# A change to a kernel

A Trainium2 kernel in raw Bass. Each change is traced through the code before it is run; then its result is given, and at the end why.

## The inputs

From the reference program:

~~~python
D_MODEL = 1024
BATCH = 1
SEQ = 128
DEPTH = 2
DEC_BATCH = 1
DEC_SEQ = 256
PAST_LEN = 128
GRID_W = 64
CHUNK = 128
Q_BLOCK = 128
EPS = 1e-6
H_SSD = 8
P_SSD = 64
D_SSD = H_SSD * P_SSD
G_SSD = 2
N_SSD = 64
CONV_W = 5
CONV_DIM = D_SSD + 2 * G_SSD * N_SSD
SSD_PROJ = D_SSD + CONV_DIM + 2 * H_SSD
H_RET = 4
DK_RET = 64
DV_RET = 64
D_RET = H_RET * DV_RET
RET_PROJ = 2 * H_RET * DK_RET + 2 * H_RET * DV_RET
H_MLA = 4
Q_RANK = 256
KV_RANK = 128
NOPE_DIM = 64
ROPE_DIM = 32
V_DIM = 64
D_MLA = H_MLA * V_DIM
MLA_PROJ = Q_RANK + KV_RANK + ROPE_DIM
ROPE_BASE = 10000.0
D_MIX = D_SSD + D_RET + D_MLA
D_IN = SSD_PROJ + RET_PROJ + MLA_PROJ
D_FF = -(-8 * D_MODEL // (3 * 256)) * 256
kernel_name = 'hybrid_ssd_retention_mla_diffusion_step'
~~~

The reference program's inputs, by name, type and shape:

~~~text
x_prompt: float32 [1, 128, 1024]
x_sample: float32 [1, 256, 1024]
c: float32 [1, 1024]
state_ssd: float32 [1, 2, 2, 8, 64, 64]
state_ret: float32 [1, 2, 2, 4, 64, 64]
cache_mla_ckv: float32 [1, 2, 128, 128]
cache_mla_krope: float32 [1, 2, 128, 32]
c_ctx: float32 [1024]
w_ada: float32 [2, 1024, 6144]
b_ada: float32 [2, 6144]
norm1_w: float32 [2, 1024]
w_in: float32 [2, 1024, 2736]
ssd_conv_w: float32 [2, 5, 768]
ssd_conv_b: float32 [2, 768]
ssd_dt_bias: float32 [2, 2, 8]
ssd_A_log: float32 [2, 2, 8]
ssd_D: float32 [2, 8]
ssd_norm_w: float32 [2, 512]
ret_decay_logit: float32 [2, 2, 4]
ret_gn_w: float32 [2, 256]
mla_q_norm_w: float32 [2, 256]
mla_w_uq: float32 [2, 256, 384]
mla_kv_norm_w: float32 [2, 128]
mla_w_ukv: float32 [2, 128, 512]
w_out: float32 [2, 1024, 1024]
norm2_w: float32 [2, 1024]
ffn_w1: float32 [2, 1024, 5632]
ffn_w2: float32 [2, 2816, 1024]
final_norm_w: float32 [1024]
~~~

## The kernel

This version passes the check below. Parts that the changes do not touch are left out, as marked.

~~~python
from contextlib import ExitStack
import numpy as np
import concourse.bass as bass
from concourse import mybir
F32 = mybir.dt.float32
F32R = mybir.dt.float32r
BF16 = mybir.dt.bfloat16
ALU = mybir.AluOpType
ACT = mybir.ActivationFunctionType
AX_X = mybir.AxisListType.X
P = 128
D = 1024
KD = D // P
DEPTH = 2
CTX, LAT = 128, 256
T = CTX + LAT
NCH = T // P
EPS = 1e-6
HS, HSG, NS = 8, 4, 64
HR, HM = 4, 4
RANKQ, RANKKV, ROPE, NOPE = 256, 128, 32, 64
DFF = 2816
KF = DFF // P
# ... lines 24 to 30 left out
BLK = KD * 2 * P
N_WIN, N_WOUT, N_F1, N_F2 = 11, 4, KF, 2 * KD
KW2 = KD // 2
F2BLK = KH2 * P
NB = N_WIN + N_WOUT + N_F1 + N_F2
TB = T + 2
FFN = N_WIN + N_WOUT
DOWN = FFN + N_F1
PART_TILES = 8
# ... lines 40 to 51 left out
(C_N2, C_CW, C_CB, C_SN, C_GN, C_QN, C_KN, C_DSK, C_DTB, C_ALOG, C_LGB, C_LGC, C_H0S, C_H0R, C_CKV, C_KR,
 C_UQ, C_UKV, SMALLW) = columns(KD, CONVW * 6, 6, 4, 2, 2, 1, 4, 16, 16, 8, 4, 512, 256, P, P, 768, 512)
(K_ID, K_ONE, K_EPS, K_BADA, K_FN, K_COND, K_N1, K_SUM, EARLY) = columns(P, P, 1, DEPTH * 48, KD, 2 * KD, DEPTH * KD, 2)
(K_U, K_L, K_SU, K_SL, K_BD, K_PF, K_PB, K_IP, K_IB, K_COS, K_SIN, K_PERM, K_PC, K_SEL, CONSTW) = \
    [EARLY + w for w in columns(*[P] * 9, LAT, LAT, NOPE + ROPE, 2, HS)]
# ... lines 57 to 63 stand in the diff
def program(nc, x_d, const_d, small_d, win_d, wdt_d, wout_d, wf1_d, wf2_d, wada0_d, wada_d, y_d, sssd_d, sret_d, ckv_d, kr_d):
    with ExitStack() as ctx:
        def sb(name, shape, dt=F32, stack=ctx):
            return stack.enter_context(nc.sbuf_tensor(name, shape, dt))
# ... lines 68 to 84 left out
        w_used = sem("w_used")
# ... lines 86 to 110 left out
        cc_ready = sem("cc_ready")
# ... lines 112 to 117 left out
        gsq_ready = sem("gsq_ready")
        ms_ready = sem("ms_ready")
        ln_ready = sem("ln_ready")
        y0_ready = sem("y0_ready")
        rstd_ready = sem("rstd_ready")
# ... lines 123 to 125 left out
        u_raw = sem("u_raw")
        u_ready = sem("u_ready")
# ... lines 128 to 148 left out
        qsc_ready = sem("qsc_ready")
# ... lines 150 to 153 left out
        ssd_y = sem("ssd_y")
        gates_ready = sem("gates_ready")
        ssd_gated = sem("ssd_gated")
# ... lines 157 to 159 left out
        kv_ready = sem("kv_ready")
        rvt_ready = sem("rvt_ready")
        rst_ps = sem("rst_ps")
        ret_state = sem("ret_state")
        rscore_ps = sem("rscore_ps")
        rprob_ready = sem("rprob_ready")
        qr_ready = sem("qr_ready")
        ry_ps = sem("ry_ps")
        ry_taken = sem("ry_taken")
        mu_ps = sem("mu_ps")
        centred = sem("centred")
        qn_ready = sem("qn_ready")
        ck_ready = sem("ck_ready")
        krot_ps = sem("krot_ps")
        kr_ready = sem("kr_ready")
        kh_rope = sem("kh_rope")
        q_ps = sem("q_ps")
        q_taken = sem("q_taken")
        rot_ps = sem("rot_ps")
        q_ready = sem("q_ready")
# ... lines 180 to 190 left out
        mix_src = sem("mix_src")
# ... lines 192 to 198 left out
        hid_lo_ready = sem("hid_lo_ready")
        y_ready = sem("y_ready")
        dve_step = sem("dve_step")
# ... lines 202 to 207 stand in the diff
        whi, wlo = sb("whi", [P, 2, BLK], F32R), sb("wlo", [P, 2, BLK], F32R)
        dthi, dtlo = sb("dthi", [P, P], F32R), sb("dtlo", [P, P], F32R)
        adas = sb("adas", [P, 4, BLK // 2])
        small = sb("small", [P, SMALLW])
# ... lines 212 to 217 left out
        nv, ny, nt = (sb(n, [P, 2, T]) for n in ("nv", "ny", "nt"))
# ... lines 219 to 222 left out
        ps = ctx.enter_context(nc.psum_tensor("ps", [P, 8, 512], F32))
# ... lines 224 to 231 left out
        with ExitStack() as region:
# ... lines 233 to 243 left out
            late = sb("late", [P, 512], F32, region)[:]
# ... lines 245 to 250 left out
            with ExitStack() as part:
# ... lines 252 to 255 left out
                stm = sb("stm", [P, 2, 2, P], F32, part)
                with ExitStack() as edge:
                    ec = sb("ec", [P, 2, HSG, P], F32, edge)
                    cstack = sb("cstack", [P, 2, LAT], F32, edge)
                gsq = sb("gsq", [P, 4, T], F32, part)
# ... lines 261 to 266 stand in the diff
            kvt, qr = xt, (ew[:, :, 0:2, :], stm)
            rp = ew[:, :, 2:4, :]
            vtr = [stm[:, b].rearrange("p g i -> p (g i)") for b in range(2)]
            ry, ry2 = (xt[:].rearrange("p c n -> p (c n)")[:, b * 2 * T:(b + 1) * 2 * T]
                       .rearrange("p (m t) -> p m t", m=2) for b in range(2))
            with ExitStack() as part:
                kh = sb("kh", [P, HM, 512], F32, part)
                sb("attention_gap", [P, 6 * CONVT + NCH * 512 - HM * 512], F32, part)
# ... lines 275 to 281 stand in the diff
                mix_b2 = sb("mix_b2", [P, 2, T], F32R, part)
            mix_t = [(h_hi[:, k, 0:T], h_lo[:, k, 0:T]) for k in range(KW2)] + [
                (mix_b[:, k, :], mix_b[:, KW2 + k, :] if k < 2 else mix_b2[:, k - 2, :])
                for k in range(KW2)]
# ... lines 286 to 290 left out
        def cc(k, n=P):
            return const[:, k:k + n]
        def sc(k, n=1):
            return small[:, k:k + n]
# ... lines 295 to 298 left out
        ident, ones = cc(K_ID), cc(K_ONE)
        tri = (cc(K_U), cc(K_L))
        after = (cc(K_SL), cc(K_SU))
        eps = cc(K_EPS, 1)
        STATE_JOBS = ((0, 0), (0, 1), (1, 0), (2, 1))
# ... lines 304 to 310 left out
        def _(sp):
            def load_ada(p, k, w=1):
                for half in range(w):
                    b = k * w + half
                    sp.wait_ge(ada_used, p * KD + b + 1)
                    sp.dma_start(adas[:, b % 4, :], wada_d[(p - 2) * KD + b]).then_inc(ada_in[b % 4], 16)
            def load_w(L, n, src, width=BLK, i=0, per=0):
                j = slot(L, n)
                sp.wait_ge(w_split, i * per + (L * NB + n + 1))
                sp.dma_start(stage[:, j, 0:width], src).then_inc(stage_in[j], 16)
            def load_dt(L):
                if L:
                    sp.wait_ge(hid_lo_ready, L * KF)
                sp.dma_start(dt_stage, wdt_d[L]).then_inc(dt_in, 16)
            def load_win(L, n):
                load_w(L, n, win_d[L * N_WIN + n])
            sp.dma_start(const[:, 0:EARLY], const_d[:, 0:EARLY]).then_inc(const_in, 16)
            sp.dma_start(x[:, 0:KD // 2, :], x_d[:, 0:KD // 2, :]).then_inc(x_in0, 16)
            for L in range(DEPTH):
# ... lines 330 to 332 left out
                if L == 0:
                    sp.wait_ge(ada0_in[4], 16)
                    sp.dma_start(small[:], small_d[0]).then_inc(small_in, 16)
                    sp.wait_ge(ada0_in[6], 16)
                    sp.dma_start(const[:, EARLY:CONSTW], const_d[:, EARLY:CONSTW]).then_inc(rest_in, 16)
                for k in ADA_BESIDE[0]:
                    load_ada(L * 6 + 2, k)
                for n in range(2, N_WIN):
# ... lines 341 to 343 left out
                    if n == 7:
                        sp.wait_ge(ssd_state, L * 3 + 1)
                        sp.dma_start(sssd_d[L], sout[:].rearrange("p a b -> p (a b)")).then_inc(stored, 16)
# ... lines 347 to 350 left out
                sp.wait_ge(ret_state, L * 4 + 2)
                sp.dma_start(sret_d[L], rout[:]).then_inc(stored, 16)
                sp.wait_ge(ck_ready, L * 3 + 3)
                sp.dma_start(ckv_d[L], ck[:, 0:CTX]).then_inc(stored, 16)
                sp.dma_start(kr_d[L], u[KR0:KR0 + ROPE, U_KR, 0:CTX]).then_inc(stored, 16)
# ... lines 356 to 362 left out
                if L + 1 < DEPTH:
                    sp.wait_ge(fact2, L * 2 + 2)
                    sp.dma_start(small[:], small_d[L + 1]).then_inc(small_in, 16)
                with sp.Fori(1, L * 2 + (N_F1 // 2 - 4)) as i:
# ... lines 367 to 373 stand in the diff
                with sp.Fori(0, N_F2 // 2) as i:
                    for j in range(2):
                        load_w(L, DOWN + j, wf2_d[L * N_F2 + i * 2 + j], F2BLK, i, 2)
            for k in range(0, KD, 2):
                sp.wait_ge(y_ready, k + 2)
                sp.dma_start(y_d[:, k:k + 2, :], sq[:, k:k + 2, :]).then_inc(stored, 16)
            sp.wait_ge(stored, 16 * (4 * DEPTH + KD // 2))
        @block.tensor
        def _(pe):
            mm, tp = nc.tensor.matmul, nc.tensor.transpose
# ... lines 384 to 392 left out
            def w_ready(L, n, i=0, per=0):
                pe.wait_ge(w_split, i * per + (L * NB + n + 3))
            def wide_block(L, n, b, i=0, width=TB):
# ... lines 396 to 399 left out
                last.then_inc(w_used, 1)
            def ada_block(p, k, w=1):
                for half in range(w):
                    b = k * w + half
                    pe.wait_ge(ada_in[b % 4], p * 32 + 16 * (b // 4) - 48)
                    for j in range(4):
                        last = mm(ps[j * CW:(j + 1) * CW, 4, half * 256:half * 256 + 256], cond[:, k, :],
                                  adas[:, b % 4, j * 256:(j + 1) * 256], start=(b == 0), stop=(b == w * KD - 1))
                    last.then_inc(ada_used, 1)
# ... lines 409 to 413 left out
            def sum_squares(summed, total, squared, newest):
# ... lines 415 to 417 left out
                mm(ps[:, 7, 0:T], ones, newest, start=False, stop=True).then_inc(ms_ready, 1)
            pe.sem_inc(w_used, 2)
# ... lines 420 to 488 left out
            for L in range(DEPTH):
# ... lines 490 to 529 left out
                pe.wait_ge(u_raw if L else u_ready, 4)
# ... lines 531 to 550 left out
                for c in range(NCH):
                    for g in range(2):
# ... lines 553 to 561 left out
                        for hh in range(HSG):
                            h = g * HSG + hh
                            for d in range(2):
                                i0 = (2 * c + d) * P
                                last = mm(ps[:, 5 + d, hh * P:hh * P + P], sel[:, h:h + 1].to_broadcast([P, P]),
                                          cumt[:, i0:i0 + P], start=True, stop=True)
                        last.then_inc(row_ps, 1)
                        win_block(L, 5 + q)
                        if q == 5:
                            pe.wait_ge(seg_ready, L * 6 + 6)
                            pe.wait_ge(ec_ready, L * 8 + 8)
                            pe.wait_ge(stm_ready, L * 12 + 12)
                            pe.wait_ge(u_ready, L * N_WIN + 6)
                            for cr in range(NCH):
                                for t in range(4):
# ... lines 577 to 580 left out
                        if g == 0 and c:
                            pe.wait_ge(ssd_y, L * 3 + c)
# ... lines 583 to 585 left out
                        for pair in range(2):
                            heads = (2 * pair, 2 * pair + 1)
                            outs = [ps[o:o + 64, 4, (2 * g + pair) * P:(2 * g + pair) * P + P] for o in (0, 64)]
                            for hh, out in zip(heads, outs):
                                h = g * HSG + hh
                                last = mm(out, xt[:, c, h * 64:h * 64 + 64], ew[:, q % 2, hh, :], start=True, stop=(c == 0))
                            if c:
                                for hh, out in zip(heads, outs):
# ... lines 594 to 619 stand in the diff
                        rows = slice((r % 2) * 64, (r % 2) * 64 + 64)
# ... lines 621 to 631 stand in the diff
                    for m in range(2):
                        outs = [(2 * m + o, ps[o * 64:o * 64 + 64, m, c * P:c * P + P]) for o in range(2)]
                        for r, out in outs:
                            last = mm(out, kvt[:, c, 256 + r * 64:320 + r * 64], rp[:, r % 2, r // 2, :], start=True,
                                      stop=(c == 0))
                        if c:
                            for r, out in outs:
                                last = mm(out, enter_r[c - 1][:, r * 64:r * 64 + 64], qr[c - 1][:, r // 2, r % 2, :], start=False, stop=True)
# ... lines 640 to 681 stand in the diff
                    if kt >= 2:
# ... lines 683 to 694 stand in the diff
                        w_ready(L, n)
                    for k in range(KW2):
                        last = split_mm(ps[:, b, 0:T], wtile(slot(L, n), (m % 4) * KW2 + k), mix_t[half * KW2 + k], k, KW2)
                    last.then_inc(w_used if m % 4 == 3 else wo_ps, 1)
                def keys(c):
                    return (0, 1) if c == 0 else (CTX, 3)
                for i in range(NATT + 3):
                    if i == 2:
                        ada_turn(L * TURNS + 2, 2)
                    if i < NATT:
                        c, h = ATT[i]
                        k0, nk = keys(c)
# ... lines 707 to 719 left out
                    if 0 <= i - 3:
                        a = i - 3
                        c, h = ATT[a]
# ... lines 723 to 728 stand in the diff
                        last.then_inc(my_ps, 1)
                    if 0 <= i - 3 < KD:
                        m = i - 3
                        if m == 0:
                            pe.wait_ge(mix_ready, L * KD + KW2)
# ... lines 734 to 737 left out
                def wout_part(m, k0, k1):
# ... lines 739 to 741 left out
                    if k1 == KW2:
                        last.then_inc(w_used if m % 4 == 3 else wo_ps, 1)
# ... lines 744 to 766 left out
                last.then_inc(w_used, 1)
# ... lines 768 to 804 left out
        def _(act):
# ... lines 806 to 815 left out
            def rstd(val, src, width, inv):
                act.wait_ge(ms_ready, val)
                act.wait_ge(rstd_ready, val)
                y = ny[:, 0:width, :]
                f(y, src, ACT.Ln, bias=eps, scale=inv).then_inc(ln_ready, 1)
                act.wait_ge(ln_ready, val)
                f(y, y, ACT.Exp, scale=-0.5).then_inc(y0_ready, 1)
# ... lines 823 to 863 left out
            for L in range(DEPTH):
# ... lines 865 to 894 left out
                def first_taps(t):
                    act.wait_ge(u_ready, L * N_WIN + t // 2 + 1)
                    for a in (t, t + 1):
                        f(v[:, a, :], upad[:, a, 0:CONVT], ACT.Copy, scale=sc(C_CW + a)).then_inc(tap_ready, 1)
# ... lines 899 to 907 left out
                f(expa[:], sc(C_ALOG, 16), ACT.Exp).then_inc(exps_ready, 1)
                act.wait_ge(abs_ready, L + 1)
                f(sps[:], spp[:], ACT.Exp, scale=-1.0).then_inc(exps_ready, 1)
# ... lines 911 to 918 left out
                f(cum[:].rearrange("p d c h -> p (d c h)"), ps[:, 5, 0:48], ACT.Copy).then_inc(cum_ready, 1)
                f(tedt[:].rearrange("p d c h -> p (d c h)"), ps[:, 5, 48:96], ACT.Exp).then_inc(cum_ready, 1)
                f(cd[:], ps[:, 5, 96:96 + HS], ACT.Exp).then_inc(cum_ready, 1)
                act.wait_ge(cumt_ps, L + 1)
                f(cumt[:], cum_rows, ACT.Copy).then_inc(cumt_hi, 1)
# ... lines 924 to 928 left out
                for c in range(NCH):
                    act.wait_ge(tr_ps, L * 4 + c + 1)
                    f(xt[:, c, :], ps[:, (6, 7, 0)[c], :], ACT.Copy).then_inc(tr_ready, 1)
# ... lines 932 to 935 left out
                for g in range(2):
                    rows = slice(g * 64, g * 64 + 64)
                    for half in range(2):
                        f(cstack[half * 64:half * 64 + 64, g, :], v[rows, 5, CS[1]:CS[1] + LAT], ACT.Copy).then_inc(cc_ready, 1)
                act.wait_ge(tr_ps, L * 4 + 4)
                f(bt[:].rearrange("p c n -> p (c n)"), ps[:, 5, P:P + T], ACT.Copy).then_inc(tr_ready, 1)
                for c in range(NCH):
                    for g in range(2):
                        q = 2 * c + g
                        if c:
                            act.wait_ge(row_ps, L * 6 + q + 1)
                            act.wait_ge(y_ps, L * 6 + q)
                            for d in range(2):
                                half = slice(d * 64, d * 64 + 64)
                                f(ec[half, g].rearrange("p h i -> p (h i)"), ps[half, 5 + d, :], ACT.Exp).then_inc(ec_ready, 1)
                        split_next(4 + q)
                        act.wait_ge(seg_ready, L * 6 + q + 1)
                        w = ew[:, q % 2].rearrange("p h i -> p (h i)")
# ... lines 954 to 959 stand in the diff
                            win_out(10)
# ... lines 961 to 966 stand in the diff
                                for r in range(HR):
                                    f(rmt[d][:, r % 2, r // 2, :], cc((K_PF, K_PB)[d]), ACT.Exp,
                                      scale=lg[:, d * HR + r:d * HR + r + 1])
                                for m in range(2):
                                    f(rq[d][:, m, :], cc((K_IP, K_IB)[d]), ACT.Exp,
                                      scale=lg[:, 8 + 2 * m + d:9 + 2 * m + d])
                                f(ter[:, d, :], lg[:, d * HR:d * HR + HR], ACT.Exp, scale=cc(K_PC + d, 1))
                            for d, half in enumerate(halves):
                                last = f(cdr[half], lg[half, d * HR:d * HR + HR], ACT.Exp, scale=float(P))
                            last.then_inc(rexp_ready, 1)
                act.wait_ge(u_ready, L * N_WIN + N_WIN)
# ... lines 978 to 1012 stand in the diff
                        act.wait_ge(max_ready, L * NATT + i + 1)
                        if i >= 2:
                            act.wait_ge(pt_ps, L * NATT + i - 1)
                        f(pr[:, i % 2, 0:nk * P], ps[:, i % 2, 0:nk * P], ACT.Exp, bias=att[:, 1, i:i + 1], scale=SCALE,
                          accum_out=att[:, 2, i:i + 1]).then_inc(p_exp, 1)
                    if i >= 2:
# ... lines 1019 to 1023 left out
                        f(pt[:, a % 2, 0:nk * P], ps[:, 2 + a % 2, 0:nk * P], ACT.Copy).then_inc(pt_ready, 1)
# ... lines 1025 to 1037 left out
                for k in range(KD):
                    act.wait_ge(x_ready, L * 24 + k + 2 + KD)
                    scaled_high(k, 32)
                    square(k)
# ... lines 1042 to 1048 stand in the diff
                        ffn_tile(L, i, j, BLK)
                for j in range(2):
                    ffn_tile(L, N_F1 // 2 - 1, j, F2BLK)
                def down_square(t):
# ... lines 1053 to 1057 left out
                    f(nv[:, t % 2, :], x[:, t, :], ACT.Square).then_inc(sq_ready, 1)
                use_exp_and_ln()
                if L + 1 < DEPTH:
                    act.wait_ge(fact1, 2)
                    act.wait_ge(w_used, L * NB + DOWN + 2)
# ... lines 1063 to 1074 left out
        def _(dve):
            steps = [0]
            tt, ts, stt = nc.vector.tensor_tensor, nc.vector.tensor_scalar, nc.vector.scalar_tensor_tensor
            def step(ins):
                steps[0] += 1
                ins.then_inc(dve_step, 1)
                dve.wait_ge(dve_step, steps[0])
            def split_lo(L, n, width=BLK, i=0, per=0):
                g = L * NB + n
                dve.wait_ge(w_hi, i * per + (g + 1))
                tt(wlo[:, g % 2, 0:width], stage[:, g % 2, 0:width], whi[:, g % 2, 0:width].bitcast(F32), ALU.subtract)\
                    .then_inc(w_split, 1)
            def split_dt(L):
                dve.wait_ge(dt_hi, L + 1)
                tt(dtlo[:], dt_stage, dthi[:].bitcast(F32), ALU.subtract).then_inc(dt_split, 1)
# ... lines 1090 to 1092 left out
            def ada_mod(turn, p, w=1, bank=4):
                dve.wait_ge(ada_tr, turn + 1)
                for half in range(w):
                    for st in range(2):
                        t0 = (p + half) * PART_TILES
# ... lines 1098 to 1102 left out
            def rstd(val, src, width, inv):
                n, y, t = nv[:, 0:width, :], ny[:, 0:width, :], nt[:, 0:width, :]
                dve.wait_ge(ln_ready, val)
                ts(n, src, -0.5 * inv, -0.5 * EPS, ALU.mult, ALU.add)
                dve.wait_ge(y0_ready, val)
                step(tt(t, y, y, ALU.mult))
                step(tt(t, t, n, ALU.mult))
                stt(n, t, 1.5, y, ALU.add, ALU.mult).then_inc(rstd_ready, 1)
                dve.wait_ge(rstd_ready, val + 1)
# ... lines 1112 to 1122 left out
            def mix_low(L, k, src):
                dve.wait_ge(mix_hi, L * KD + k + 1)
                tt(mix_t[k][1], src, mix_t[k][0].bitcast(F32), ALU.subtract).then_inc(mix_ready, 1)
# ... lines 1126 to 1137 left out
            def mixer_gates(L):
                dve.wait_ge(mod_ready, L * TURNS + 3)
                nc.vector.tensor_copy(modl[:, 16:24, :], mod[:, base(L, 16), :]).then_inc(gate1_ready, 1)
                dve.wait_ge(gate1_ready, L + 1)
# ... lines 1142 to 1196 left out
            for L in range(DEPTH):
# ... lines 1198 to 1307 left out
                for c in range(NCH):
                    for g in range(2):
# ... lines 1310 to 1340 left out
                        if q == 1:
# ... lines 1342 to 1346 left out
                            tt(rm, rmt[0], rmt[1], ALU.add).then_inc(rmat_ready, 1)
                            ts(ter[:], ter[:], 0.125, None, ALU.mult).then_inc(rmat_ready, 1)
# ... lines 1349 to 1357 left out
                def ret_end(s):
                    c, d = STATE_JOBS[s]
                    dve.wait_ge(rst_ps, L * 4 + s + 1)
# ... lines 1361 to 1363 left out
                    else:
                        last = tt(enter_r[1 - d][half], enter_r[1 - d][half], ps[half, 5 + s % 2, 0:256], ALU.add)
                    last.then_inc(ret_state, 1)
                def ret_probs(c):
                    dve.wait_ge(rscore_ps, L * 3 + c + 1)
                    if c:
# ... lines 1370 to 1377 stand in the diff
                    z = u[:, U_Z:U_Z + 4, t0:t1]
                    tt(z, z, v[:, 0:4, c0:c0 + t1 - t0], ALU.mult).then_inc(ssd_gated, 1)
                ret_end(2)
# ... lines 1381 to 1420 stand in the diff
                        dve.wait_ge(q_ready, L * 2 + hp)
                    q = qh[rrow, 2 * hp:2 * hp + 2, CTX:T]
# ... lines 1423 to 1428 stand in the diff
                        m = i - 1
                        dve.wait_ge(gates_ready, L * 2 + 2)
                        step(stt(ry[:, m, :], ry[:, m, :], sc(C_GN + m), nv[:, m, :], ALU.mult, ALU.mult))
                        tt(ry[:, m, :], ry[:, m, :], u[:, U_G + m, :], ALU.mult).then_inc(mix_src, 1)
# ... lines 1433 to 1436 left out
                    if i < NATT:
# ... lines 1438 to 1440 left out
                        ts(att[:, 1, i:i + 1], att[:, 0, i:i + 1], -SCALE, None, ALU.mult).then_inc(max_ready, 1)
                    if i >= 1:
# ... lines 1443 to 1447 left out
                        ts(w, w, att[:, 3, a:a + 1], None, ALU.mult).then_inc(p_ready, 1)
# ... lines 1449 to 1459 left out
                for m in range(KD):
# ... lines 1461 to 1464 left out
                        scaled_low(L * 16 + KD + m, m - 1, 32)
                    if m == 5:
# ... lines 1467 to 1473 stand in the diff
                    shifted_from(j, 2 * j)
                    tt(t[:], ps[:, 2 * j:2 * j + 2, 0:T], over(nv[:, 0, :], 2), ALU.mult).then_inc(up_raw, 1)
                    split_lo(L, FFN + j + 2, width, i, 2)
                    dve.wait_ge(silu_ready, L * N_F1 + i * 2 + (j + 1))
                    for st, t0, t1 in streams:
# ... lines 1479 to 1496 left out
                if L + 1 < DEPTH:
                    dve.wait_ge(mod_ready, (L + 1) * TURNS + 2)
                    nc.vector.tensor_copy(modl[:, 0:8, :], mod[:, base(L + 1, 0), :]).then_inc(fact1, 1)
                    stt(modl[:, 8:16, :], mod[:, base(L + 1, 8), :], 1.0, spread(cc(K_N1 + (L + 1) * KD, KD), 2, [P, KD]),
                        ALU.add, ALU.mult).then_inc(fact1, 1)
                for j in range(2):
                    ffn_tile(N_F1 // 2 - 1, j, F2BLK)
                for t in range(KD):
# ... lines 1505 to 1510 left out
                    dve.wait_ge(w_used, L * NB + DOWN + 2 * t + 1 + 3)
# ... lines 1512 to 1518 left out
            for k in range(KD):
                stt(sq[:, k, :], x[:, k, :], cc(K_FN + k, 1), nv[:, 0, :], ALU.mult, ALU.mult).then_inc(y_ready, 1)
        @block.gpsimd
        def _(pool):
            g = nc.gpsimd
            dtv = dts[:, 0:48].rearrange("p (c d h) -> p c d h", c=NCH, d=2)
            for L in range(DEPTH):
                pool.wait_ge(abs_ready, L + 1)
                g.tensor_copy(late, small[:, C_H0S:C_H0S + 512]).then_inc(h0_copied, 1)
# ... lines 1528 to 1620 left out
def kernel(x_prompt, x_sample, c, state_ssd, state_ret, cache_mla_ckv, cache_mla_krope, c_ctx, w_ada, b_ada, norm1_w,
# ... lines 1622 to 1628 left out
    def tiles(a):
# ... lines 1630 to 1661 left out
    small = cat([
# ... lines 1663 to 1668 left out
        arr(mla_w_ukv).reshape(n, P, HM, 2, 64).transpose(0, 1, 3, 2, 4).reshape(n, P, 512)], axis=2)
# ... lines 1670 to 1691 left out
~~~

## The check

Each version is built for the chip and then run in the instruction-level simulator with its race detector on. The run must end, and the outputs must be finite and agree with the reference within bounds. A version can fail by a data race, a semaphore race, a deadlock, NaN or inf, wrong values, a read of memory that it has not written, or a refusal by the build. The simulator fills memory that was never written with NaN and refuses most reads of bytes that still belong to an earlier tile.

## Change 1, to the kernel above

~~~diff
--- before.py
+++ after.py
@@ -57,7 +57,7 @@
 U_RQ, U_RK, U_RV, U_MQ, U_CKV, U_KR, U_Z, U_G = 0, 2, 4, 6, 8, 9, 10, 14
 KR0 = NOPE
 CUMR = (0, 64, 96)
-RSTD = 6
+RSTD = 5
 SUMS = KD - 2
 ATT = [(c, h) for c in range(NCH) for h in range(HM)]
 NATT = len(ATT)
@@ -202,6 +202,8 @@
         stored = sem("stored")
         stage_in, ada_in = (stage_in0, stage_in1), (ada_in0, ada_in1, ada_in2, ada_in3)
         x = sb("x", [P, KD, T])
+        with ExitStack() as place:
+            sq_b, sq_c = (sb(n, [P, KD, TB], F32, place)[:, KW2:KD, 0:T] for n in ("sq_b", "sq_c"))
         h_hi, h_lo = sb("h_hi", [P, KD, TB], F32R), sb("h_lo", [P, KD, TB], F32R)
         shifted = sb("shifted", [P, 2, 2, 2])
         stage = sb("stage", [P, 2, BLK])
@@ -261,6 +263,7 @@
                 cumt = sb("cumt", [P, 2 * T], BF16, part)
                 vte = [a[:, d].rearrange("p h i -> p (h i)") for a in (ew, amat) for d in range(2)]
             lat = slice(LATC + 2, LATC + 2 + LAT)
+            rt = late.rearrange("p (a t) -> p a t", a=2)
             rmt = [upad[:, 2 * d:2 * d + 2, lat].rearrange("p o (m i) -> p o m i", m=2) for d in range(2)]
             rm = upad[:, 4:6, lat].rearrange("p o (m i) -> p o m i", m=2)
             rq = [upad[:, 2 * d:2 * d + 2, 2:2 + CTX] for d in range(2)]
@@ -275,7 +278,7 @@
                 ck = sb("ck", [P, 512], F32, part)
                 kr = sb("kr", [P, 512], F32, part)
                 vm = sb("vm", [P, 4, 256], F32, part)
-                rt = sb("rt", [P, 2, LAT], F32, part)
+                sb("rotation_gap", [P, 2, LAT], F32, part)
                 qh = sb("qh", [P, HM, T], F32, part)
             with ExitStack() as part:
                 sb("mix_gap", [P, 6 * CONVT + 2 * T], F32, part)
@@ -367,7 +370,7 @@
                     load_up(i)
                 for t in range(3 - 2 * L):
                     load_up(t + L * 2 + N_F1 // 2 - 4)
-                    sp.wait_ge(rstd_ready, L * RSTD + 7)
+                    sp.wait_ge(rstd_ready, L * RSTD + 6)
                     for k in range(KD):
                         load_ada(t + L * 6 + 5, k)
                 load_up(N_F1 // 2 - 1)
@@ -594,26 +597,18 @@
                                     s0 = (g * HSG + hh) * 64
                                     last = mm(out, enter[c - 1][:, s0:s0 + 64], ec[:, g, hh, :], start=False, stop=True)
                         last.then_inc(y_ps, 1)
-                def mean_square(n, tiles):
-                    pe.wait_ge(gsq_ready, L * 4 + n)
-                    for m, src in enumerate(tiles):
-                        last = mm(ps[:, 7, 0:T], ones, src, start=(m == 0), stop=(m == len(tiles) - 1))
-                    last.then_inc(ms_ready, 1)
-                for s, (c, d) in enumerate(STATE_JOBS):
-                    pe.wait_ge(kv_ready, L * 3 + max(c + 1, min(s + 1, 2)))
-                    pe.wait_ge(rvt_ready, L * 4 + s + 1)
-                    if s >= 2:
-                        pe.wait_ge(ret_state, L * 4 + s - 1)
-                    for r in range(HR):
-                        last = mm(ps[d * 64:d * 64 + 64, 5 + s % 2, r * 64:r * 64 + 64],
-                                  kvt[:, c, r * 64:r * 64 + 64], vtr[s % 2][:, r * 64:r * 64 + 64], start=True, stop=True)
-                    last.then_inc(rst_ps, 1)
-                pe.wait_ge(ssd_y, L * 3 + 3)
-                ada_block(L * 6 + 3, 0, 2)
-                ada_block(L * 6 + 3, 1, 2)
-                pe.wait_ge(ret_state, L * 4 + 4)
-                pe.wait_ge(u_ready, L * N_WIN + N_WIN)
-                for c in range(NCH):
+                def ret_states(jobs):
+                    for s in jobs:
+                        c, d = STATE_JOBS[s]
+                        pe.wait_ge(kv_ready, L * 3 + max(c + 1, min(s + 1, 2)))
+                        pe.wait_ge(rvt_ready, L * 4 + s + 1)
+                        if s >= 2:
+                            pe.wait_ge(ret_state, L * 4 + s - 1)
+                        for r in range(HR):
+                            last = mm(ps[d * 64:d * 64 + 64, 5 + s % 2, r * 64:r * 64 + 64],
+                                      kvt[:, c, r * 64:r * 64 + 64], vtr[s % 2][:, r * 64:r * 64 + 64], start=True, stop=True)
+                        last.then_inc(rst_ps, 1)
+                def ret_scores(c):
                     if c:
                         pe.wait_ge(rprob_ready, L * 3 + c)
                     for r in range(HR):
@@ -621,11 +616,7 @@
                         last = mm(ps[:, 2 + r % 2, (r // 2) * P:(r // 2) * P + P], u[rows, U_RK + r // 2, c * P:c * P + P],
                                   u[rows, U_RQ + r // 2, c * P:c * P + P], start=True, stop=True)
                     last.then_inc(rscore_ps, 1)
-                    if c:
-                        pe.wait_ge(rstd_ready, L * RSTD + 2 + c)
-                    mean_square(c + 1, ([gsq[:, m, :] for m in range(4)], [gsq[:, m, :] for m in range(2)],
-                                        [gsq[:, 2, :]])[c])
-                    ada_block(L * 6 + 3, 2 + c, 2)
+                def ret_values(c):
                     pe.wait_ge(rprob_ready, L * 3 + c + 1)
                     if c:
                         pe.wait_ge(qr_ready, L * 8 + 4 * c)
@@ -640,42 +631,58 @@
                     last.then_inc(ry_ps, 1)
                 hrow = slice(0, NOPE + ROPE)
                 perm = const[hrow, K_PERM:K_PERM + NOPE + ROPE]
-                mm(ps[hrow, 5, 0:LAT], perm, u[hrow, U_KR, CTX:T], start=True, stop=True).then_inc(krot_ps, 1)
-                pe.wait_ge(ry_taken, L + 1)
-                for m in range(2):
-                    last = mm(ps[:, m, 0:T], cc(K_BD), ry[:, m, :], start=True, stop=True)
-                last.then_inc(mu_ps, 1)
-                ada_block(L * 6 + 3, 5, 2)
+                pe.wait_ge(gsq_ready, L * 4 + 2)
+                pe.wait_ge(u_raw if L else u_ready, 10)
+                for m in range(3):
+                    last = mm(ps[:, m // 2, 0:T], ones, sq_b[:, m, :], start=(m != 1), stop=(m != 0))
+                last.then_inc(ms_ready, 1)
+                ret_states((0, 1))
+                pe.wait_ge(ssd_y, L * 3 + 3)
+                ada_block(L * 6 + 3, 0, 2)
+                ada_block(L * 6 + 3, 1, 2)
                 pe.wait_ge(qn_ready, L * 2 + 2)
-                pe.wait_ge(rprob_ready, L * 3 + 3)
                 for h in range(HM):
-                    if h == 2:
-                        pe.wait_ge(centred, L + 1)
-                        pe.wait_ge(gsq_ready, L * 4 + 4)
-                        for m in range(2):
-                            last = mm(ps[:, m, 0:T], cc(K_BD), ry2[:, m, :], start=True, stop=True)
-                        last.then_inc(ms_ready, 1)
                     if h >= 2:
                         pe.wait_ge(q_taken, L * HM + h - 1)
                     for k in range(2):
                         c0 = C_UQ + k * 384 + h * 96
-                        last = mm(ps[0:96, 2 + h % 2, 0:T], small[:, c0:c0 + 96], u[:, U_MQ + k, :],
+                        last = mm(ps[0:96, h % 2, 0:T], small[:, c0:c0 + 96], u[:, U_MQ + k, :],
                                   start=(k == 0), stop=(k == 1))
                     last.then_inc(q_ps, 1)
-                ada_block(L * 6 + 3, 6, 2)
-                pe.wait_ge(kr_ready, L * 3 + 3)
+                ret_states((2, 3))
+                pe.wait_ge(u_ready, L * N_WIN + N_WIN)
+                ret_scores(0)
+                mm(ps[hrow, 7, 0:LAT], perm, u[hrow, U_KR, CTX:T], start=True, stop=True).then_inc(krot_ps, 1)
+                ada_block(L * 6 + 3, 2, 2)
+                pe.wait_ge(ret_state, L * 4 + 4)
                 pe.wait_ge(q_taken, L * HM + HM)
                 for h in range(HM):
                     last = mm(ps[hrow, 5 + h // 2, (h % 2) * LAT:(h % 2) * LAT + LAT], perm, qh[hrow, h, CTX:T],
                               start=True, stop=True)
                     if h % 2:
                         last.then_inc(rot_ps, 1)
+                ret_values(0)
+                ret_scores(1)
+                pe.wait_ge(gsq_ready, L * 4 + 3)
+                pe.wait_ge(kr_ready, L * 3 + 3)
+                for m in range(4):
+                    last = mm(ps[:, 7, 0:T], ones, sq_c[:, m, :], start=(m == 0), stop=(m == 3))
+                last.then_inc(ms_ready, 1)
+                ret_values(1)
+                ret_scores(2)
+                ada_block(L * 6 + 3, 3, 2)
+                ret_values(2)
+                ada_block(L * 6 + 3, 4, 2)
                 pe.wait_ge(ck_ready, L * 3 + 3)
                 for hp in range(2):
                     c0 = C_UKV + hp * 128
                     mm(ps[:, 2 + hp, 0:512], small[:, c0:c0 + 128], ck[:, 0:512], start=True, stop=True).then_inc(k_ps, 1)
+                pe.wait_ge(ry_taken, L + 1)
+                for m in range(2):
+                    last = mm(ps[:, m, 0:T], cc(K_BD), ry[:, m, :], start=True, stop=True)
+                last.then_inc(mu_ps, 1)
                 wv = small[:, C_UKV + 256:C_UKV + 512]
-                pe.wait_ge(rstd_ready, L * RSTD + 5)
+                pe.wait_ge(rstd_ready, L * RSTD + 4)
                 for kt in range(4):
                     if kt == 1:
                         pe.wait_ge(k_ready, L * HM + 2)
@@ -683,12 +690,18 @@
                         pe.wait_ge(vm_ready, L * 4 + kt - 1)
                     mm(ps[:, 2 if kt % 2 else 7, 0:256], ck[:, kt * P:kt * P + P], wv, start=True, stop=True)\
                         .then_inc(vm_ps, 1)
+                ada_block(L * 6 + 3, 5, 2)
+                pe.wait_ge(q_ready, L * 2 + 2)
+                pe.wait_ge(centred, L + 1)
+                pe.wait_ge(gsq_ready, L * 4 + 4)
+                for m in range(2):
+                    last = mm(ps[:, 5 + m, 0:T], cc(K_BD), ry2[:, m, :], start=True, stop=True)
+                last.then_inc(ms_ready, 1)
+                ada_block(L * 6 + 3, 6, 2)
                 ada_block(L * 6 + 3, 7, 2)
-                pe.wait_ge(q_ready, L * 2 + 2)
                 pe.wait_ge(kh_rope, L + 1)
                 pe.wait_ge(k_ready, L * HM + HM)
                 pe.wait_ge(vm_ready, L * 4 + 4)
-                pe.wait_ge(rstd_ready, L * RSTD + 6)
                 def wout_tile(half, m, b):
                     n = N_WIN + 2 * half + m // 4
                     if m % 4 == 0:
@@ -723,6 +736,8 @@
                         k0, nk = keys(c)
                         pe.wait_ge(pt_ready, L * NATT + a + 1)
                         o = (h % 2) * 64
+                        if a == 0:
+                            pe.wait_ge(rstd_ready, L * RSTD + 5)
                         for kt in range(nk):
                             last = mm(ps[o:o + 64, 5 + h // 2, c * P:c * P + P], vm[:, k0 // P + kt, h * 64:h * 64 + 64],
                                       pt[:, a % 2, kt * P:kt * P + P], start=(kt == 0), stop=(kt == nk - 1))
@@ -954,6 +969,9 @@
                         f(w, w, ACT.Exp).then_inc(e_ready, 1)
                         win_out(4 + q)
                         if q == 5:
+                            act.wait_ge(w_used, L * NB + N_WIN + 2)
+                            f(sq_b[:, 0:2, :], u[:, U_MQ:U_MQ + 2, :], ACT.Square).then_inc(gsq_ready, 1)
+                            f(sq_b[:, 2, :], u[:, U_CKV, :], ACT.Square).then_inc(gsq_ready, 1)
                             for cr in range(NCH - 1):
                                 act.wait_ge(kv_ps, L * 3 + cr + 1)
                                 f(kvt[:, cr, :], ps[:, 5 + cr, :], ACT.Copy).then_inc(kv_ready, 1)
@@ -961,6 +979,12 @@
                             act.wait_ge(y_ps, L * 6 + 6)
                             act.wait_ge(kv_ps, L * 3 + NCH)
                             f(kvt[:, NCH - 1, :], ps[:, 5 + NCH - 1, :], ACT.Copy).then_inc(kv_ready, 1)
+                            act.wait_ge(ms_ready, L * RSTD + 2)
+                            act.wait_ge(rstd_ready, L * RSTD + 2)
+                            f(ny[:, 0, :], ps[:, 0, 0:T], ACT.Ln, bias=eps, scale=1.0 / RANKQ)
+                            f(ny[:, 1, :], ps[:, 1, 0:T], ACT.Ln, bias=eps, scale=1.0 / RANKKV).then_inc(ln_ready, 1)
+                            act.wait_ge(ln_ready, L * RSTD + 2)
+                            f(ny[:], ny[:], ACT.Exp, scale=-0.5).then_inc(y0_ready, 1)
                         if q == 0:
                             act.wait_ge(rest_in, 16)
                             for d in range(2):
@@ -978,35 +1002,29 @@
                 f(u[:, U_Z:U_Z + 4, :], u[:, U_Z:U_Z + 4, :], ACT.Silu).then_inc(gates_ready, 1)
                 f(u[:, U_G:U_G + 2, :], u[:, U_G:U_G + 2, :], ACT.Silu).then_inc(gates_ready, 1)
                 use_exp_and_ln()
-                act.wait_ge(ssd_gated, L * 2 + 2)
-                f(gsq[:], u[:, U_Z:U_Z + 4, :], ACT.Square).then_inc(gsq_ready, 1)
                 rrow = slice(KR0, KR0 + ROPE)
                 f(ck[:, P:2 * P], sc(C_CKV, P), ACT.Copy).then_inc(ck_ready, 1)
                 f(kr[rrow, 0:CTX], u[rrow, U_KR, 0:CTX], ACT.Copy).then_inc(kr_ready, 1)
                 f(kr[rrow, CTX:2 * P], small[rrow, C_KR:C_KR + P], ACT.Copy).then_inc(kr_ready, 1)
+                for h in range(HM):
+                    act.wait_ge(q_ps, L * HM + h + 1)
+                    f(qh[0:96, h, :], ps[0:96, h % 2, 0:T], ACT.Copy).then_inc(q_taken, 1)
+                act.wait_ge(ssd_gated, L * 2 + 2)
+                f(sq_c, u[:, U_Z:U_Z + 4, :], ACT.Square).then_inc(gsq_ready, 1)
                 split_hi(L, N_WIN + 1)
-                rstd(L * RSTD + 2, ps[:, 7:8, 0:T], 1, 1.0 / (HS * 64))
-                f(gsq[:, 0:2, :], u[:, U_MQ:U_MQ + 2, :], ACT.Square).then_inc(gsq_ready, 1)
-                f(gsq[:, 2, :], u[:, U_CKV, :], ACT.Square).then_inc(gsq_ready, 1)
+                rstd(L * RSTD + 3, ps[:, 7:8, 0:T], 1, 1.0 / (HS * 64))
                 act.wait_ge(w_used, L * NB + N_WIN + 2)
                 for k in range(4):
                     mix_high(L, k, u[:, U_Z + k, :])
-                rstd(L * RSTD + 3, ps[:, 7:8, 0:T], 1, 1.0 / RANKQ)
-                rstd(L * RSTD + 4, ps[:, 7:8, 0:T], 1, 1.0 / RANKKV)
-                for h in range(HM):
-                    act.wait_ge(q_ps, L * HM + h + 1)
-                    f(qh[0:96, h, :], ps[0:96, 2 + h % 2, 0:T], ACT.Copy).then_inc(q_taken, 1)
-                    if h == 0:
-                        act.wait_ge(centred, L + 1)
-                        f(ry2[:], ry[:], ACT.Square).then_inc(gsq_ready, 1)
-                    if h == 1:
-                        rstd(L * RSTD + 5, ps[:, 0:2, 0:T], 2, 1.0)
                 for h in range(HM):
                     act.wait_ge(k_ps, L * 2 + h // 2 + 1)
                     f(kh[0:64, h, :], ps[h % 2 * 64:h % 2 * 64 + 64, 2 + h // 2, 0:512], ACT.Copy).then_inc(k_ready, 1)
                 for kt in range(4):
                     act.wait_ge(vm_ps, L * 4 + kt + 1)
                     f(vm[:, kt, :], ps[:, 2 if kt % 2 else 7, 0:256], ACT.Copy).then_inc(vm_ready, 1)
+                act.wait_ge(centred, L + 1)
+                f(ry2[:], ry[:], ACT.Square).then_inc(gsq_ready, 1)
+                rstd(L * RSTD + 4, ps[:, 5:7, 0:T], 2, 1.0)
                 for i in range(NATT + 2):
                     if i < NATT:
                         nk = 1 if ATT[i][0] == 0 else 3
@@ -1042,7 +1060,7 @@
                     if k == 4:
                         split_hi(L, FFN)
                 split_hi(L, FFN + 1)
-                rstd(L * RSTD + 6, ps[:, 7:8, 0:T], 1, 1.0 / D)
+                rstd(L * RSTD + 5, ps[:, 7:8, 0:T], 1, 1.0 / D)
                 nc.scalar.preload_act_table(ACT.Silu)
                 with act.Fori(0, N_F1 // 2 - 1) as i:
                     for j in range(2):
@@ -1370,8 +1388,23 @@
                         dve.wait_ge(ry_ps, L * 3 + c)
                     tt(rp[:], ps[:, 2:4, 0:256].rearrange("p o (m i) -> p o m i", m=2), rm, ALU.mult)\
                         .then_inc(rprob_ready, 1)
+                n, y, t = nv[:], ny[:], nt[:]
+                dve.wait_ge(ln_ready, L * RSTD + 2)
+                for m, rank in enumerate((RANKQ, RANKKV)):
+                    ts(nv[:, m, :], ps[:, m, 0:T], -0.5 / rank, -0.5 * EPS, ALU.mult, ALU.add)
+                dve.wait_ge(y0_ready, L * RSTD + 2)
+                step(tt(t, y, y, ALU.mult))
+                step(tt(t, t, n, ALU.mult))
+                stt(n, t, 1.5, y, ALU.add, ALU.mult).then_inc(rstd_ready, 1)
+                dve.wait_ge(rstd_ready, L * RSTD + 3)
+                for m in range(2):
+                    q = u[:, U_MQ + m, :]
+                    stt(q, q, sc(C_QN + m), nv[:, 0, :], ALU.mult, ALU.mult).then_inc(qn_ready, 1)
                 ret_end(0)
                 ret_end(1)
+                for k0, t0, t1 in ((0, 0, CTX), (2 * P, CTX, T)):
+                    stt(ck[:, k0:k0 + t1 - t0], u[:, U_CKV, t0:t1], sc(C_KN), nv[:, 1, t0:t1], ALU.mult, ALU.mult)\
+                        .then_inc(ck_ready, 1)
                 dve.wait_ge(ssd_y, L * 3 + 3)
                 dve.wait_ge(gates_ready, L * 2 + 1)
                 for c0, t0, t1 in ((0, 0, CTX), (LATC, CTX, T)):
@@ -1381,40 +1414,15 @@
                 ret_end(3)
                 dve.wait_ge(rmat_ready, L * 2 + 2)
                 ret_probs(0)
-                split_lo(L, N_WIN + 1)
-                rstd(L * RSTD + 2, ps[:, 7:8, 0:T], 1, 1.0 / (HS * 64))
-                for m in range(4):
-                    z = u[:, U_Z + m, :]
-                    stt(z, z, sc(C_SN + m), nv[:, 0, :], ALU.mult, ALU.mult).then_inc(mix_src, 1)
-                ret_probs(1)
-                dve.wait_ge(mix_src, L * 6 + 4)
-                rstd(L * RSTD + 3, ps[:, 7:8, 0:T], 1, 1.0 / RANKQ)
-                for m in range(2):
-                    q = u[:, U_MQ + m, :]
-                    stt(q, q, sc(C_QN + m), nv[:, 0, :], ALU.mult, ALU.mult).then_inc(qn_ready, 1)
-                ret_probs(2)
-                for m in range(4):
-                    mix_low(L, m, u[:, U_Z + m, :])
-                dve.wait_ge(qn_ready, L * 2 + 2)
-                dve.wait_ge(ry_ps, L * 3 + 3)
-                nc.vector.tensor_copy(ry[:], ps[:, 0:2, 0:T]).then_inc(ry_taken, 1)
-                rstd(L * RSTD + 4, ps[:, 7:8, 0:T], 1, 1.0 / RANKKV)
-                for k0, t0, t1 in ((0, 0, CTX), (2 * P, CTX, T)):
-                    stt(ck[:, k0:k0 + t1 - t0], u[:, U_CKV, t0:t1], sc(C_KN), nv[:, 0, t0:t1], ALU.mult, ALU.mult)\
-                        .then_inc(ck_ready, 1)
-                dve.wait_ge(mu_ps, L + 1)
-                tt(ry[:], ry[:], ps[:, 0:2, 0:T], ALU.subtract).then_inc(centred, 1)
                 rrow = slice(KR0, KR0 + ROPE)
                 cos, sin = const[rrow, K_COS:K_COS + LAT], const[rrow, K_SIN:K_SIN + LAT]
                 dve.wait_ge(krot_ps, L + 1)
-                tt(rt[rrow, 0, :], ps[rrow, 5, 0:LAT], sin, ALU.mult)
+                tt(rt[rrow, 0, :], ps[rrow, 7, 0:LAT], sin, ALU.mult)
                 step(tt(kr[rrow, 256:512], u[rrow, U_KR, CTX:T], cos, ALU.mult))
                 tt(kr[rrow, 256:512], kr[rrow, 256:512], rt[rrow, 0, :], ALU.add).then_inc(kr_ready, 1)
                 dve.wait_ge(kr_ready, L * 3 + 3)
+                dve.wait_ge(ssd_gated, L * 2 + 2)
                 nc.vector.tensor_copy(kh[rrow, :, :], over(kr[rrow, :], HM)).then_inc(kh_rope, 1)
-                mixer_gates(L)
-                dve.wait_ge(ck_ready, L * 3 + 3)
-                rstd(L * RSTD + 5, ps[:, 0:2, 0:T], 2, 1.0)
                 for hp in range(2):
                     dve.wait_ge(rot_ps, L * 2 + hp + 1)
                     if hp:
@@ -1423,6 +1431,25 @@
                     tt(rt[rrow], ps[rrow, 5 + hp, :].rearrange("p (h t) -> p h t", h=2), over(sin, 2), ALU.mult)
                     step(tt(q, q, over(cos, 2), ALU.mult))
                     tt(q, q, rt[rrow], ALU.add).then_inc(q_ready, 1)
+                ret_probs(1)
+                split_lo(L, N_WIN + 1)
+                dve.wait_ge(qn_ready, L * 2 + 2)
+                dve.wait_ge(ck_ready, L * 3 + 3)
+                rstd(L * RSTD + 3, ps[:, 7:8, 0:T], 1, 1.0 / (HS * 64))
+                ret_probs(2)
+                for m in range(4):
+                    z = u[:, U_Z + m, :]
+                    stt(z, z, sc(C_SN + m), nv[:, 0, :], ALU.mult, ALU.mult).then_inc(mix_src, 1)
+                dve.wait_ge(ry_ps, L * 3 + 3)
+                nc.vector.tensor_copy(ry[:], ps[:, 0:2, 0:T]).then_inc(ry_taken, 1)
+                for m in range(4):
+                    mix_low(L, m, u[:, U_Z + m, :])
+                dve.wait_ge(mu_ps, L + 1)
+                dve.wait_ge(ry_taken, L + 1)
+                tt(ry[:], ry[:], ps[:, 0:2, 0:T], ALU.subtract).then_inc(centred, 1)
+                mixer_gates(L)
+                dve.wait_ge(mix_src, L * 6 + 4)
+                rstd(L * RSTD + 4, ps[:, 5:7, 0:T], 2, 1.0)
                 ada_rows(L * 6 + 3, 2)
                 for i in range(NATT + 1):
                     if i in (1, 2):
@@ -1467,7 +1494,7 @@
                         split_lo(L, FFN)
                 scaled_low(L * 16 + 2 * KD, KD - 1, 32)
                 split_lo(L, FFN + 1)
-                rstd(L * RSTD + 6, ps[:, 7:8, 0:T], 1, 1.0 / D)
+                rstd(L * RSTD + 5, ps[:, 7:8, 0:T], 1, 1.0 / D)
                 def ffn_tile(i, j, width):
                     t = (ny, nt)[j]
                     dve.wait_ge(w_used, L * NB + i * 2 + (FFN + j + 3))
~~~

### Trace

1. Hunks in order.
- `RSTD` 6 to 5: thresholds on `ms_ready`, `ln_ready`, `y0_ready`, `rstd_ready`.
- New `sq_b`, `sq_c`, freed before `h_hi`, `h_lo`, same shape: they alias tiles 4..7 of `h_hi` and `h_lo`.
- `rt` becomes a view of `late`; `rotation_gap` holds its old space.
- SP: `rstd_ready` wait +7 to +6.
- PE: retention split into functions; q/ckv sums go to banks 0, 1; q projections to banks 0, 1; krot to bank 7; z sum reads `sq_c` into bank 7; ry2 sum to banks 5, 6; the last `rstd_ready` wait moves to `a == 0`.
- ACT: squares into `sq_b` at q == 5, inline Ln/Exp, `qh` copies earlier, `sq_c`, renumbered `rstd`.
- DVE: inline rstd, `qn`/`ck` earlier, rotations before `ret_probs(1)`, renumbered `rstd`.

2. Counts. Old per layer: values +2..+6, then next layer's +1, six in all. New: +2 (q and ckv together), +3 (z), +4 (ry2), +5, five in all. `rstd(val)` leaves `rstd_ready` at val+1. L=0: inline gives 3, z gives 4, ry2 gives 5, FFN gives 6. PE `+ 4` before vm (bank 7 free of z), `+ 5` at `a == 0` (banks 5, 6 free of ry2), SP `+ 6` all match. `gsq_ready`: 1, 2 (`sq_b`), 3 (`sq_c`), 4 (`ry2`); PE waits 2, 3, 4 agree. For L=1 each adds 5 or 4 consistently.

3. `sq_b` over `h_hi`. Are the win matmuls finished? `act.wait_ge(w_used, L * NB + N_WIN + 2)` = 13 with the initial `sem_inc(w_used, 2)`: all 11 blocks done; `win_block(L, 10)` is issued at q = 5 before anything needing ACT's later work. Is `u[U_MQ]`, `u[U_CKV]` (tiles 6..8) written? Blocks hold two tiles; with 6 conv tiles first, these are blocks 6, 7, taken by `win_out(6)`, `win_out(7)` at q = 2, 3. The body of `win_out` is left out. `mix_t` uses `h_hi[:, 0:4]`, disjoint from 4..7; the norm2 rewrite comes after `x_ready`.

4. Sum matmuls, m = 0, 1, 2: bank 0 start, bank 0 stop, bank 1 start and stop. Correct groups. Banks 0, 1 last held win blocks; `u_raw if L else u_ready, 10` has no L term, like the passing line with 4. ACT's `win_out(9)` precedes the `gsq_ready` increments; bank 0 also served `tr_ps` (`(6, 7, 0)[c]`), read long before. Which banks blocks 9 and 10 use is left out.

5. Deadlock? ACT at q == 5 waits `ms_ready` 2; PE needs `gsq_ready` 2, issued earlier on ACT, and `y_ps` 6 needs only earlier ACT work. DVE inline rstd waits `ln_ready` 2, `y0_ready` 2 before `ret_end(0)`; PE `ret_states((0, 1))` follows the sums and needs `kv_ready` 2, from ACT's `kvt` copies at q == 5, and `rvt_ready` 2, from left-out lines on Pool. PE `qn_ready` 2 is met; q h=2 waits `q_taken` 1 from ACT after Silu, behind `u_ready` 11. `ret_states((2, 3))` follows; DVE `ret_end(2)` waits there, while ACT's four copies need only `q_ps`. `ssd_gated` comes before `ret_end(2)`. Later: `ret_values(0)` needs `rprob` 1; `kr_ready` 3 and `gsq` 3 arrive; DVE `q_ready` chain needs `rot_ps`, issued before. `ck_ready` 3: two DVE, one ACT. ACT `mix_high` needs `mix_src`, after `ret_probs(2)`, after `ret_scores(2)`, which PE issues without needing ACT further. k and vm copies follow; `mu_ps` precedes vm on PE; `centred` follows `mix_low`. No cycle forms.

6. Banks. DVE `ts` reads banks 0, 1 after `ln_ready`, so after ACT's second Ln; the first Ln carries no increment but the Trainium skill, PSUM page, gives ScalarE a strict FIFO queue. q projections overwrite 0, 1 after `qn_ready`, behind `rstd_ready` 3. `ret_values(0)` writes 0, 1 after `q_taken` 4. Bank 7 krot: last reader is ACT's `kvt` copy for chunk 2, `kv_ready` 3, waited in job s = 3 (`c + 1 = 3`). z sum into bank 7 waits `kr_ready` 3, which includes the DVE add stepped after the krot read. Rot into 5, 6 waits `ret_state` 4; ry2 sum into 5, 6 waits `q_ready` 2. `ret_states((0,1))` into 5, 6 waits `kv_ready` 1 and 2, as before. k matmuls into 2, 3: the dropped `rprob_ready` 3 wait is covered by `ret_values(2)`.

7. `nv`, `ny`, `nt`. z rstd overwrites `nv[:, 0]` after `qn_ready` 2 and `ck_ready` 3 waits; ry2 rstd after `mix_src` 4. ACT's inline Ln waits `rstd_ready` 2. ACT `rstd(+3)` writes `ny` after `rstd_ready` 3. These close.

8. `rt` in `late`. Pool writes `late` with h0 at layer start; the readers of `late` are left out. DVE writes `rt` after `ssd_y` 3, `ret_end(3)` and `krot_ps`. `enter_r` is read by `ret_values(1)`, `(2)` afterwards; its definition is left out. `rt[rrow, 0]` is rewritten at hp = 0 after the `kr_ready` 3 wait.

9. Attention buffers written earlier: do they alias live data? Offsets in floats from the shared part base: `kh` 0..2048, gap up to `6*CONVT + 1536`, then `ck`, `kr`, `vm`, gap, `qh`. So `kh` lies over the first `6*CONVT` region, and the gap also spans `xt` (`NCH*512`). `rm`, `rq`, `rmt` are views of `upad` (6 tiles), `v` has 6 tiles of width CONVT. The added `dve.wait_ge(ssd_gated, L * 2 + 2)` before the `kh` rope copy shows `kh` lies over `v`, whose last read is the gate; that closes it, and `ret_probs(1)` reading `rm` is then unaffected. `ck` starts right after `xt`, in the SSD part; `ew` is next in use there (`qr[0] = ew[:, :, 0:2]`, `rp = ew[:, :, 2:4]`, `vte`), then `amat`, `stm`, `ec`.

10. Testing `ck`. If `ew` ([P, 2, 4, 128], 1024 floats) follows `xt`, `ck` covers `ew[:, 0]` and `kr` covers `ew[:, 1]`. DVE writes `ck[0:128]`, `ck[256:512]`; ACT writes `ck[128:256]`, before `ret_probs(0)` writes `rp` and before `ret_values(1)` reads `qr[0]`. Yet the passing code wrote ACT's `ck[:, P:2P]` and `kr` before `ret_values(1)` with no clash, so `ck`, `kr` do not overlap `qr[0]`; the premise is corrected: `ew` is not there. The declarations are left out. What is new is that DVE's `ck` write precedes `dve.wait_ge(ssd_y, L * 3 + 3)`; it follows `ret_end(0)`, whose `rst_ps` comes after all SSD matmuls on PE.

11. `qh`. It starts 2560 floats past `xt`, 1536 long. ACT writes it after `q_ps`, now before `ret_states((2, 3))` and `ret_values`, which read `vtr`/`qr[1]` in `stm`. `stm` is followed by `ec` (1024), `cstack`, with `gsq` over `ec`. The move of squares out of `gsq` and of `rt` out of its slot fits `rt` lying on `stm` (both 512 floats) and `qh` on `gsq` (both 1536). `ec` is then last read by SSD matmuls, earlier on PE than `q_ps`; `cstack` readers precede `ec`'s use.

12. Weighing. Counts agree, no cycle forms, each reused bank has a printed wait. The riskiest access is DVE's early `ck` write and `rt` over `late`, resting on left-out layout; on printed lines `rst_ps` and `ssd_y` order them. The riskiest printed access, the `qh` copy over `gsq`/`ec`, is closed by `act.wait_ge(q_ps, ...)`. The forecast is a pass, with a data race through aliasing as the likeliest alternative.

Verdict before the run: it passes the check (chance of passing: 57 in 100).

### Result

The version passed the check. It also gave the right result on a Trainium2 chip.

## Why change 1 passed

A near version failed with a data race:

~~~text
RaceCondition: Single-core race (core 0)
WRITE(gsq) without proper synchronization with prior op WRITE(ec) which is DVE instruction #227, but this WRITE is only synchronized with DVE instructions through #226.
Prior Instruction I-6612 : DVE TensorTensor wait:S[cc_ready]>=4 out=[dt.float32@ec_set+512:[[1024, 128], [1, 512]]] in=[dt.float32@ec_set+512:[[1024, 128], [1, 512]], dt.float32@cstack_set+384:[[512, 128], [0, 4], [1, 128]]] op=AluOpType.mult  update:S[qsc_ready]++1
Current Instruction I-5334 : ACT Activation out=[dt.float32@gsq_set:[[1536, 128], [1, 768]]] in=[dt.float32@u_set+2304:[[6144, 128], [1, 768]], 0, 1, 0] func=ActivationFunctionType.Square  update:S[gsq_ready]++1
~~~

From that version to this one (the hunks that bear on the fault; 4 others are left out):

~~~diff
--- before.py
+++ after.py
@@ -203,4 +203,6 @@
         stage_in, ada_in = (stage_in0, stage_in1), (ada_in0, ada_in1, ada_in2, ada_in3)
         x = sb("x", [P, KD, T])
+        with ExitStack() as place:
+            sq_b, sq_c = (sb(n, [P, KD, TB], F32, place)[:, KW2:KD, 0:T] for n in ("sq_b", "sq_c"))
         h_hi, h_lo = sb("h_hi", [P, KD, TB], F32R), sb("h_lo", [P, KD, TB], F32R)
         shifted = sb("shifted", [P, 2, 2, 2])
@@ -635,4 +632,9 @@
                 hrow = slice(0, NOPE + ROPE)
                 perm = const[hrow, K_PERM:K_PERM + NOPE + ROPE]
+                pe.wait_ge(gsq_ready, L * 4 + 2)
+                pe.wait_ge(u_raw if L else u_ready, 10)
+                for m in range(3):
+                    last = mm(ps[:, m // 2, 0:T], ones, sq_b[:, m, :], start=(m != 1), stop=(m != 0))
+                last.then_inc(ms_ready, 1)
                 ret_states((0, 1))
                 pe.wait_ge(ssd_y, L * 3 + 3)
@@ -966,15 +968,9 @@
                         w = ew[:, q % 2].rearrange("p h i -> p (h i)")
                         f(w, w, ACT.Exp).then_inc(e_ready, 1)
-                        if q == 5:
-                            f(gsq[:, 0:2, :], u[:, U_MQ:U_MQ + 2, :], ACT.Square).then_inc(gsq_ready, 1)
-                            f(gsq[:, 2, :], u[:, U_CKV, :], ACT.Square).then_inc(gsq_ready, 1)
                         win_out(4 + q)
                         if q == 5:
-                            act.wait_ge(ms_ready, L * RSTD + 2)
-                            act.wait_ge(rstd_ready, L * RSTD + 2)
-                            f(ny[:, 0, :], ps[:, 0, 0:T], ACT.Ln, bias=eps, scale=1.0 / RANKQ)
-                            f(ny[:, 1, :], ps[:, 1, 0:T], ACT.Ln, bias=eps, scale=1.0 / RANKKV).then_inc(ln_ready, 1)
-                            act.wait_ge(ln_ready, L * RSTD + 2)
-                            f(ny[:], ny[:], ACT.Exp, scale=-0.5).then_inc(y0_ready, 1)
+                            act.wait_ge(w_used, L * NB + N_WIN + 2)
+                            f(sq_b[:, 0:2, :], u[:, U_MQ:U_MQ + 2, :], ACT.Square).then_inc(gsq_ready, 1)
+                            f(sq_b[:, 2, :], u[:, U_CKV, :], ACT.Square).then_inc(gsq_ready, 1)
                             for cr in range(NCH - 1):
                                 act.wait_ge(kv_ps, L * 3 + cr + 1)
~~~

The weakest place is ScalarE's pair of squares at `q == 5`. The rule comes from the code and the message: a tensor declared after an `ExitStack` closes reuses the freed bytes, so `gsq` lies over `ec`.

The near version ran `f(gsq[:, 0:2, :], u[:, U_MQ:U_MQ + 2, :], ACT.Square)` there. That is I-5334: input offset 2304 = 6 × 384, output floats 0..767. I-6612 is VectorE writing `ec` floats 512..1023 (`g = 1`), so floats 512..767 overlap. The last printed wait before the square was `seg_ready`, likely the source of the order through #226; the `ec` write is #227. In the kernel before the change, the first `gsq` write stood behind `act.wait_ge(ssd_gated, L * 2 + 2)`.

This version writes `sq_b`, declared in a scope closed before `h_hi`, sliced `[:, KW2:KD, 0:T]`: the three squares land on tiles 4..6 of `h_hi`, off `ec` and off tiles 0..3, which `mix_t` uses. The earlier users of those bytes are likely the win-block matmuls. `act.wait_ge(w_used, L * NB + N_WIN + 2)` holds the squares until 13 for L = 0: the initial 2 plus 11 blocks. TensorE then reads `sq_b` behind `pe.wait_ge(gsq_ready, L * 4 + 2)`. A version without the `w_used` wait: not run.

The trace in hindsight. Step 3 decided it, closing the `sq_b` squares with the `w_used` wait at 13; step 2's counts recompute. Step 11's `gsq` over `ec` is confirmed by the near version's message. Step 11 explained the move off `gsq` by `qh` lying there, a guess from equal sizes; for the `u[:, U_MQ:U_MQ + 2, :]` square the message names `ec`, and it shows nothing about where `qh` lies. Step 12 ranked `ck`, `rt` and `qh` riskiest and omitted the squares. Steps 3, 4 and 5 rested partly on left-out lines (`win_out`, block banks, `rvt_ready`), steps 8 to 11 on inferred layout. The pass settles, for the race detector, the doubts over `rt` in `late`, the early `ck` write and `qh`.

To carry over. When a write into a scratch tensor moves earlier in a raw Bass kernel, list the tensors that share its bytes through closed `ExitStack` scopes, and find a wait on the writing engine (for its own accesses, a wait or an explicit drain) that covers each engine's last access to each.
